# A change to a kernel

A Trainium2 kernel in Tile. Each change is traced through the code before it is run; then its result is given, and at the end why.

## The inputs

From the reference program:

~~~python
D_MODEL = 1024
BATCH = 1
SEQ = 512
DEPTH = 2
GRID_W = 64
CTX_LEN = 256
HEAD_DIM = 64
N_HEADS = D_MODEL // HEAD_DIM
HEADS_A = N_HEADS // 2
HEADS_B = N_HEADS - HEADS_A
GQA_GROUP = 4
KV_A = HEADS_A // GQA_GROUP
KV_B = HEADS_B // GQA_GROUP
WINDOW = 128
Q_BLOCK = 128
HEADS_C = D_MODEL // (2 * HEAD_DIM)
FFN_HIDDEN = ((8 * D_MODEL // 3 + 255) // 256) * 256
ROPE_THETA = 10000.0
EPS = 1e-6
NEG_INF = -1e30
N_EVEN = (DEPTH + 1) // 2
N_ODD = DEPTH // 2
EVEN_IN = (HEADS_A + 2 * KV_A + HEADS_B + 2 * KV_B) * HEAD_DIM
EVEN_OUT = (HEADS_A + HEADS_B) * HEAD_DIM
ODD_IN = 3 * 2 * HEADS_C * HEAD_DIM
ODD_OUT = HEADS_C * 2 * HEAD_DIM
kernel_name = "hybrid_dit_window_axial_diff_prefix"
_drawn_inputs = setup_inputs
def setup_inputs(seed: int = 0) -> dict:
    key = jax.random.key(seed)
    ks = jax.random.split(key, 26)
    f32 = jnp.float32
    def nrm(k, shape, s):
        return jax.random.normal(k, shape, f32) * s
    def gain(k, shape):
        return 1.0 + 0.02 * jax.random.normal(k, shape, f32)
    D, F, d = D_MODEL, FFN_HIDDEN, HEAD_DIM
    return {
        "x": nrm(ks[0], (BATCH, SEQ, D), 1.0),
        "c": nrm(ks[1], (BATCH, D), 1.0),
        "ctx": nrm(ks[2], (BATCH, CTX_LEN, D), 1.0),
        "c_ctx": nrm(ks[3], (D,), 1.0),
        "mod_w": nrm(ks[4], (DEPTH, D, 6 * D), 0.5 * D ** -0.5),
        "mod_b": nrm(ks[5], (DEPTH, 6 * D), 0.02),
        "norm_mix_w": gain(ks[6], (DEPTH, D)),
        "norm_ffn_w": gain(ks[7], (DEPTH, D)),
        "ev_w_in": nrm(ks[8], (N_EVEN, D, EVEN_IN), D ** -0.5),
        "ev_w_out": nrm(ks[9], (N_EVEN, EVEN_OUT, D), EVEN_OUT ** -0.5),
        "ev_qn_a": gain(ks[10], (N_EVEN, d)),
        "ev_kn_a": gain(ks[11], (N_EVEN, d)),
        "ev_qn_b": gain(ks[12], (N_EVEN, d)),
        "ev_kn_b": gain(ks[13], (N_EVEN, d)),
        "ev_sink_a": nrm(ks[14], (N_EVEN, HEADS_A), 0.5),
        "od_w_in": nrm(ks[15], (N_ODD, D, ODD_IN), D ** -0.5),
        "od_w_out": nrm(ks[16], (N_ODD, ODD_OUT, D), ODD_OUT ** -0.5),
        "od_qn": gain(ks[17], (N_ODD, d)),
        "od_kn": gain(ks[18], (N_ODD, d)),
        "od_lq1": nrm(ks[19], (N_ODD, d), 0.1),
        "od_lk1": nrm(ks[20], (N_ODD, d), 0.1),
        "od_lq2": nrm(ks[21], (N_ODD, d), 0.1),
        "od_lk2": nrm(ks[22], (N_ODD, d), 0.1),
        "od_subln": gain(ks[23], (N_ODD, 2 * d)),
        "ffn_w_in": nrm(ks[24], (DEPTH, D, 2 * F), D ** -0.5),
        "ffn_w_out": nrm(ks[25], (DEPTH, F, D), F ** -0.5),
    }
def setup_inputs(seed=0):
    import zlib
    import numpy as np
    out = dict(_drawn_inputs(seed))
    spreads = {}
    factors = {'norm_mix_w': 8.0,
     'norm_ffn_w': 6.625,
     'ev_qn_a': 8.0,
     'ev_kn_a': 8.0,
     'ev_qn_b': 8.0,
     'ev_kn_b': 8.0,
     'ev_sink_a': 8.0,
     'od_qn': 8.0,
     'od_kn': 8.0,
     'od_lq1': 8.0,
     'od_lk1': 8.0,
     'od_lq2': 37.516,
     'od_lk2': 8.0,
     'od_subln': 197.35}
    for name, (base, spread) in spreads.items():
        noise = np.random.default_rng([zlib.crc32(name.encode()), seed]).standard_normal(out[name].shape)
        drawn = base * np.exp(spread * noise) if base else spread * noise
        out[name] = __import__('jax').numpy.asarray(drawn.astype(out[name].dtype))
    for name, factor in factors.items():
        out[name] = (out[name] * factor).astype(out[name].dtype)
    return out
~~~

## The kernel

This version passes the check below. Parts that the changes do not touch are left out, as marked.

~~~python
import math
from contextlib import ExitStack, contextmanager
from itertools import islice
import numpy as np
import concourse.bass as bass
import concourse.tile as tile
from concourse import mybir
from concourse._compat import with_exitstack
F32 = mybir.dt.float32
F32R = mybir.dt.float32r
BF16 = mybir.dt.bfloat16
AF = mybir.ActivationFunctionType
# ... lines 13 to 16 left out
D = 1024
KT = D // P
SEQ = 512
CTX = 256
NT = (SEQ + CTX) // P
# ... lines 22 to 24 left out
FFN = 2816
# ... lines 26 to 30 left out
CTX_FIRST = (4, 5, 0, 1, 2, 3)
# ... lines 32 to 47 left out
def backbone(es: ExitStack, tc: tile.TileContext, x, c, ctx, c_ctx, mod_w, mod_b, norm_mix_w, norm_ffn_w,
# ... lines 49 to 54 left out
    keep = es.enter_context(tc.tile_pool(name="keep", bufs=1))
# ... lines 56 to 59 left out
    turn = {"acc": 0, "tr": 0, "sum": 0}
    def phase_pool(name, side="left", **kw):
        return tc.tile_pool(name=name, bufs=1, side=side, reuse_waits="tile", **kw)
    class Pool:
        def __init__(self, name, side="left", **kw):
            self.cm = phase_pool(name, side, **kw)
            self.pool = self.cm.__enter__()
        def close(self):
            self.cm.__exit__(None, None, None)
    def raw_tile(shape, name):
        return keep.tile(shape, F32, name=name, tag="raw", bufs=2)
    def acc_tile(name, n=512, one=None):
        if one is None:
            one = turn["acc"] = 1 - turn["acc"]
        return p_1.tile([P, 512], F32, name=name, tag=f"acc{one}")[:, :n]
# ... lines 75 to 81 left out
    def behind(*names):
        with ExitStack() as st:
            for name in names:
                if name in turn:
                    st.enter_context(tc.issue_after(turn[name].ins))
            yield
# ... lines 88 to 117 left out
    bcol = cp.tile([P, 2, 6, KT], F32, name="bcol")
    nc.vector.tensor_copy(bcol.rearrange("p l j k -> p (l j k)"), pb)
    s_pad = cp.tile([P, KT, 32], F32, name="s_pad")
# ... lines 121 to 128 left out
    modc = [cp.tile([P, 6, KT, 2], F32, name=f"modc{l}") for l in range(2)]
    aff = [cp.tile([P, 2, KT, 2], F32, name=f"aff{l}") for l in range(2)]
    def mod_steps(l, part, n, new_tile, pool, bank, wide=None, room=("modr", 1)):
        width, pieces = 256, 2
        c0 = part * D + n * width
        ps = p_1.tile([P, width], F32, name="mod", tag=bank) if wide is None else \
            wide.pool.tile([P, 1024], F32, name="mod", tag="sc", bufs=2)[:, :width]
        kp = KT // pieces
        for pc in range(pieces):
            w = new_tile([P, kp, width], "modw")
            nc.sync.dma_start(
                w, mod_w[l, pc * kp * P:(pc + 1) * kp * P, c0:c0 + width].rearrange("(j p) n -> p j n", p=P))
            for a in range(kp):
                k = pc * kp + a
                j = k % 4
                nc.tensor.matmul(ps[32 * j:32 * j + 32, :], s_pad[:, k, :], w[:, a, :],
                                 start=k < 4, stop=k >= 4, tile_position=(0, 32 * j))
        r = pool.tile([P, width], F32, name="modr", tag=room[0], bufs=room[1])
        turn["modr"] = nc.scalar.copy(r, ps)
        yield
        nb = width // P
        k0, k1 = n * nb, (n + 1) * nb
        pc2 = p_1.tile([P, nb, 2], F32, name="modcol", tag=bank)
        for b in range(nb):
            nc.tensor.matmul(pc2[:, b, :], r[:, b * P:(b + 1) * P], sel2, start=True, stop=True)
        add_mod(l, part, k0, k1, pc2, 2)
    def mod_chunk(*args, **kw):
        for _ in mod_steps(*args, **kw):
            pass
    def mod_stream(groups, pool, bank):
# ... lines 159 to 164 left out
        def load(g, c, pc):
            l, part, n, streams = c
            w = pool.tile([P, 4, width], F32, name="modw", tag="mw", bufs=3)
            nc.sync.dma_start(w, mod_w[l, pc * 4 * P:(pc + 1) * 4 * P, part * D + n * width:
                                       part * D + (n + 1) * width].rearrange("(j p) n -> p j n", p=P))
            raws.append((g, c, pc, w))
        def products(g, c, pc, w):
            streams = c[3]
            if not pc:
                accs[c] = [pool.tile([P, width], F32, name="ma", tag="ma", bufs=6) for _ in range(streams)]
            for i, acc in enumerate(accs[c]):
                scale = [cols[:, 8 * i + 4 * pc + k:8 * i + 4 * pc + k + 1] for k in range(4)]
                if i == 0 and (streams == 2 or c[2] % 2 == 0):
                    for k in range(4):
                        if pc or k:
                            nc.vector.scalar_tensor_tensor(acc, w[:, k], scale[k], acc, ALU.mult, ALU.add)
                        else:
                            nc.vector.tensor_scalar(acc, w[:, k], scale[k], None, ALU.mult)
# ... lines 183 to 187 left out
                if pc:
                    nc.gpsimd.tensor_add(pr[:, 0], pr[:, 0], pr[:, 1])
                    nc.gpsimd.tensor_add(acc, acc, pr[:, 0])
                else:
                    nc.gpsimd.tensor_add(acc, pr[:, 0], pr[:, 1])
            if pc and c == g[-1]:
                full.append(g)
        def sums(g):
            every = [acc for c in g for acc in accs.pop(c)]
            m = len(every)
            ps = bank_tile("modrow", [P, width])
            for j, acc in enumerate(every):
                nc.tensor.matmul(ps[32 * j:32 * j + 32, :], cst[:, C_ONE:C_ONE + 32], acc, start=True, stop=True,
# ... lines 201 to 209 left out
            for l, part, n, streams in g:
                add_mod(l, part, 2 * n, 2 * n + 2, ps[:, :, i:i + streams], streams)
                i += streams
        while pieces or raws or full or rows:
            if rows:
                for _ in rows.pop():
                    pass
            if full:
                rows.append(sums(full.pop()))
                next(rows[0])
            if len(raws) == 2 or not pieces and raws:
                with behind("evac"):
# ... lines 222 to 225 left out
    def add_mod(l, part, k0, k1, ps, streams):
        mc = modc[l][:, part, k0:k1, 0:streams]
        nc.vector.tensor_tensor(mc, ps, bc(bcol[:, l, part, k0:k1], 2, streams), ALU.add)
        if part in (1, 4):
            f = 0 if part == 1 else 1
# ... lines 231 to 234 left out
    def gate_mem(l, part, i, bank=None):
        ps = tr_tile("gps", [KT, P]) if bank is None else p_1.tile([KT, P], F32, name="gps", tag=bank)
        nc.tensor.transpose(ps, modc[l][:, part, :, i], ident)
        row = small.tile([KT, P], F32, name="grow", tag="grow", bufs=2)
        nc.vector.tensor_copy(row, ps)
        mem = gmem[l, part, i] = dram.tile([KT, P], F32, name="gmem", tag=f"gmem{l}{part}{i}")
        nc.sync.dma_start(mem, row)
    def gate_row(l, part, i, pool):
        if (l, part, i) not in gmem:
            gate_mem(l, part, i)
        g = pool.tile([P, D], F32, name=f"g{i}", tag=f"g{i}")
        with tc.issue_after(turn["load"].ins):
            nc.sync.dma_start(g, dram_rows(gmem[l, part, i].rearrange("k p -> (k p)")))
        return g
    hT = [[keep.tile([P, KT, SEQ], F32R, name=f"hT{j}", tag=f"hT{j}"), None] for j in range(2)]
    def ctx_room(shape, dtype, name):
        return [keep.tile(shape, dtype, name=f"{name}{j}", tag=f"hTc{j}") for j in range(2)]
    def open_ctx():
        for j, new in enumerate(ctx_room([P, KT, TOK - SEQ], F32R, "hTc")):
# ... lines 254 to 259 left out
    def norm_steps(t, xt, l, f, pool, tags=(("nh", 2), ("nhc", 2)), room=None, bank=tr_tile, to=None, pool_scale=False):
        i = 0 if t < NTX else 1
        h, hc = room or (pool.tile([P, KT, P], F32, name=name, tag=tag, bufs=n)
# ... lines 263 to 273 left out
        for g in range(2):
# ... lines 275 to 277 left out
            ks = slice(4 * g, 4 * g + 4)
            for k in range(4):
                kk = 4 * g + k
                sc, sh = aff[l][:, f, kk, i:i + 1], modc[l][:, 3 * f, kk, i:i + 1]
                if g:
                    nc.scalar.activation(halves[g][:, k], pt[:, k, :], AF.Identity, bias=sh, scale=sc)
                else:
                    nc.vector.tensor_scalar(halves[g][:, k], pt[:, k, :], sc, sh, ALU.mult, ALU.add)
            hi, lo = (to(j, g) if to else tile_T(j, t)[:, ks] for j in range(2))
            turn["hi"] = nc.scalar.copy(hi, halves[g])
            (nc.gpsimd if g and not pool_scale else nc.vector).tensor_sub(lo, halves[g], f32(hi))
    def norm_hT(*args, **kw):
        with tc.high_priority(300):
            for _ in norm_steps(*args, **kw):
                pass
    def unit(pool, views, shape, bufs, name, sub=None, new_tile=raw_tile):
        raw = new_tile(shape, name + "r")
# ... lines 295 to 297 left out
        hi = p_hi.tile(shape, F32R, name=name + "h", tag="whi", bufs=bufs)
        lo = p_lo.tile(shape, F32R, name=name + "l", tag="wlo", bufs=bufs)
        with behind("pool_scale"):
            nc.scalar.copy(hi, raw)
            (sub or nc.vector).tensor_sub(lo, raw, f32(hi))
        return hi, lo
    def load_x(t, back=False):
        xt = keep.tile([P, D], F32, name=f"x{t}", tag="xo", bufs=6)
        src, t0 = (out if back else x, t) if t < NTX else (ctx, t - NTX)
        nc.sync.dma_start(xt, src[0, t0 * P:(t0 + 1) * P, :])
        return xt
    def rope_tables(pool, wq, wk):
        rp = raw_tile([P, NTX, 2, HD], "rp")
        nc.sync.dma_start(rp, rope)
        w = pool.tile([P, 2, HD], F32, name="rw", tag="rw")
        nc.sync.dma_start(w[:, 0, :], dram_rows(wq))
        nc.sync.dma_start(w[:, 1, :], dram_rows(wk))
        nc.vector.tensor_scalar(w[:, 0, :], w[:, 0, :], HD ** -0.5, None, ALU.mult)
        tb = pool.tile([P, 2, NTX, 2, HD], F32, name="rt", tag="rt")
        for j in range(2):
            nc.vector.tensor_tensor(tb[:, j, :, 0, :], rp[:, :, 0, :], bc(w[:, j, :], 1, NTX), ALU.mult)
            sw = swap_pairs(w[:, j, :])
            nc.vector.tensor_tensor(tb[:, j, :, 1, :].rearrange("p t (a b) -> p t a b", b=2),
                                    rp[:, :, 1, :].rearrange("p t (a b) -> p t a b", b=2),
                                    bc(sw, 1, NTX), ALU.mult)
        return w, tb
    def head_tables(pool, wq, wk, nq, nk):
        rp = raw_tile([P, NTX, 2, HD], "rp")
        nc.sync.dma_start(rp, rope)
        n = nq + nk
        w = pool.tile([P, 2, 2, HD], F32, name="rw", tag="rw")
        nc.sync.dma_start(w[:, 0, 0, :], dram_rows(wq))
        nc.sync.dma_start(w[:, 0, 1, :], dram_rows(wk))
        nc.vector.tensor_scalar(w[:, 0, 0, :], w[:, 0, 0, :], HD ** -0.5, None, ALU.mult)
        for j in range(2):
            nc.vector.tensor_copy(w[:, 1, j, :].rearrange("p (a b) -> p a b", b=2), swap_pairs(w[:, 0, j, :]))
        tb = pool.tile([P, NTX, 2, n, HD], F32, name="rt", tag="rt")
        wc = pool.tile([P, n, HD], F32, name="rc", tag="rc")
        for j, h0, m in ((0, 0, nq), (1, nq, nk)):
            nc.vector.tensor_copy(wc[:, h0:h0 + m], bc(w[:, 0, j, :], 1, m))
            for i in range(2):
                wj = bc(bc(w[:, i, j, :], 1, m), 1, NTX)
                nc.vector.tensor_tensor(tb[:, :, i, h0:h0 + m], bc(rp[:, :, i, :], 2, m), wj, ALU.mult)
        return wc, tb
    def rotate_all(raw, h0, n, t, wc, tb, pool):
        sq = pool.tile([P, n * HD], F32, name="sq", tag="qz", bufs=2)
        nc.scalar.activation(sq, raw, AF.Square)
        ss = small.tile([P, n], F32, name="qss", tag="qss")
        nc.vector.tensor_reduce(ss, sq.rearrange("p (h d) -> p h d", d=HD), AX.X, ALU.add)
        r = rsqrt(ss, n, 1.0 / HD, "q")
        y = pool.tile([P, n, HD], F32, name="qy", tag="qy", bufs=2)
        rh = raw.rearrange("p (h d) -> p h d", d=HD)
        if t >= NTX:
            nc.vector.tensor_tensor(y, rh, wc[:, h0:h0 + n], ALU.mult)
            return y, r
        z = pool.tile([P, n, HD], F32, name="qz", tag="qz", bufs=2)
        nc.vector.tensor_tensor(z.rearrange("p h (a b) -> p (h a) b", b=2),
                                swap_pairs(raw), tb[:, t, 1].rearrange("p h (a b) -> p (h a) b", b=2), ALU.mult)
        nc.vector.tensor_tensor(y, rh, tb[:, t, 0], ALU.mult)
        nc.vector.tensor_add(y, y, z)
        return y, r
    def rotate(raw, nq, nk, t, w, tb, pool):
        n = nq + nk
        sq = pool.tile([P, n * HD], F32, name="sq", tag="qz", bufs=2)
        nc.scalar.activation(sq, raw, AF.Square)
        ss = small.tile([P, n], F32, name="qss", tag="qss")
        nc.vector.tensor_reduce(ss, sq.rearrange("p (h d) -> p h d", d=HD), AX.X, ALU.add)
        r = rsqrt(ss, n, 1.0 / HD, "q")
        y = pool.tile([P, n, HD], F32, name="qy", tag="qy", bufs=2)
        rh = raw.rearrange("p (h d) -> p h d", d=HD)
        parts = [p for p in ((0, 0, nq), (1, nq, nk)) if p[2]]
        if t >= NTX:
            for j, h0, m in parts:
                nc.vector.tensor_tensor(y[:, h0:h0 + m], rh[:, h0:h0 + m], bc(w[:, j, :], 1, m), ALU.mult)
            return y, r
        z = pool.tile([P, n, HD], F32, name="qz", tag="qz", bufs=2)
        for j, h0, m in parts:
            sn = tb[:, j, t, 1, :].rearrange("p (a b) -> p a b", b=2)
            nc.vector.tensor_tensor(z[:, h0:h0 + m].rearrange("p h (a b) -> p h a b", b=2),
                                    swap_pairs(rh[:, h0:h0 + m]), bc(sn, 1, m), ALU.mult)
# ... lines 378 to 391 stand in the diff
        eng.tensor_add(xt[:, n * 512:(n + 1) * 512], xt[:, n * 512:(n + 1) * 512], tmp)
    def split(pool, src, shape, tag, bufs):
        hi = pool.tile(shape, F32R, name=tag + "h", tag=tag + "h", bufs=bufs)
        lo = pool.tile(shape, F32R, name=tag + "l", tag=tag + "l", bufs=bufs)
        turn[tag] = nc.scalar.copy(hi, src), nc.vector.tensor_sub(lo, src, f32(hi))
        return hi, lo
    def weights0(b, wp, subs, new_tile=raw_tile, loads=((0, 1), (), (2,), (3,))):
        qc, kc, vc = ((b * 256, 512 + 64 * b, 640 + 64 * b) if b < 2 else
                      (768 + (b - 2) * 256, 1280 + 64 * (b - 2), 1408 + 64 * (b - 2)))
        for u in range(4):
            if not u:
                raws = []
            for v in loads[u]:
                raws.append(new_tile([P, 2, 384], "wir"))
                for c0, c1, s in ((0, 256, qc), (256, 320, kc), (320, 384, vc)):
                    turn["load"] = nc.sync.dma_start(
                        raws[-1][:, :, c0:c1],
                        ev_w_in[0, v * 256:(v + 1) * 256, s:s + c1 - c0].rearrange("(j p) n -> p j n", p=P))
            if not u:
                yield
            raw = raws.pop(0)
            hi, lo = (wp.tile([P, 2, 384], F32R, name=f"wi{z}", tag=f"w{z}", bufs=WBUF + 1) for z in ("hi", "lo"))
            nc.scalar.copy(hi, raw)
            subs[u % len(subs)].tensor_sub(lo, raw, f32(hi))
            yield hi, lo
    def tables0(j, tabs, wp):
        tabs[j] = rope_tables(wp, *((ev_qn_a[0], ev_kn_a[0]) if j == 0 else (ev_qn_b[0], ev_kn_b[0])))
    def in_proj0(b, ws, tabs, wp, st, later, begun={}):
        kT = st.tile([P, 2, TOK], F32R, name="kT", tag="kT")
        vv = st.tile([P, NT, HD], F32, name="vv", tag="vv")
        qs = {}
        yield qs, kT, vv
        for t in CTX_FIRST:
            ps = begun[t] if t in begun else acc_tile("inps", 384, one=int(b == 0 and t == CTX_FIRST[-1]))
            for k in range(0, KT, 2):
                if k:
                    yield
                if t in begun:
                    continue
                project(ps, t, ws, 0, 384, range(k, k + 2))
            raw = wp.tile([P, 384], F32, name="qkv", tag="qkv", bufs=2)
            nc.scalar.copy(raw, ps)
            nc.gpsimd.tensor_copy(vv[:, t, :], raw[:, 320:384])
            y, r = rotate(raw[:, 0:320], 4, 1, t, *tabs[b // 2], wp)
            nc.gpsimd.tensor_tensor(y, y, bc(r, 2, HD), ALU.mult)
            qd = wp.tile([P, 4, 2, HD], F32R, name="qd", tag="qd", bufs=2)
            nc.scalar.copy(qd[:, :, 0, :], y[:, 0:4])
            nc.vector.tensor_sub(qd[:, :, 1, :], y[:, 0:4], f32(qd[:, :, 0, :]))
            kd = wp.tile([P, 2, 2, HD], F32R, name="kd", tag="kd", bufs=2)
            kb = bc(y[:, 4, :], 1, 2)
            nc.scalar.copy(kd[:, 0], kb)
            nc.gpsimd.tensor_sub(kd[:, 1], kb, f32(kd[:, 0]))
            def turn_q(t=t, qd=qd):
                pt = tr_tile("qpt", [P, 4, P], F32R)
                for h in range(4):
                    nc.tensor.transpose(pt[:, h, :], qd[:, h].rearrange("p a d -> p (a d)"), identr)
                qt = st.tile([P, 4, P], F32R, name="qt", tag="qt", bufs=6)
                nc.scalar.copy(qt, f32(pt))
                qs[t] = qt
            def turn_k(t=t, kd=kd):
                pk = tr_tile("kpt", [P, 2, P], F32R)
                for j in range(2):
                    nc.tensor.transpose(pk[:, j, :], kd[:, j].rearrange("p a d -> p (a d)"), identr)
                nc.scalar.copy(kT[:, :, t * P:(t + 1) * P], f32(pk))
            later += [turn_q, turn_k]
            yield
    def attend0(b, t, state, o_t, sink, negsink, mp):
        qs, kT, vv = state
        isA = b < 2
        if t >= NTX:
            xt0, nx = 0, 0
        elif isA:
            xt0 = max(t - 1, 0)
            nx = min(t + 2, NTX) - xt0
        else:
            xt0, nx = 0, NTX
# ... lines 468 to 477 left out
        for hp in range(2):
            nm = small.tile([P, 2], F32, name="nm", tag="nm")
            sm = small.tile([P, 2], F32, name="sm", tag="sm")
            hs = 4 * b + 2 * hp
            for hh in range(2):
                sc = p_sc.pool.tile([P, 1024], F32, name="sc", tag="sc", bufs=2)
                q = qs[t][:, 2 * hp + hh, :]
                for s0, c0, c1, last in ((256, SEQ, TOK, True), (512, k0, k1, not masks))[:2 if nx else 1]:
                    for j in range(2):
                        nc.tensor.matmul(sc[:, s0:s0 + c1 - c0], q, kT[:, j, c0:c1], start=j == 0, stop=bool(j and last))
                for a, (kk, mk) in enumerate(masks):
                    nc.tensor.matmul(sc[:, 512 + kk * P:512 + (kk + 1) * P], identb, maskb[:, mk, :],
                                     start=False, stop=a == len(masks) - 1)
                p = Pt[2 * hp + hh]
                s = sc[:, 256:256 + n]
                c1 = slice(hh, hh + 1)
                if isA:
                    mx = small.tile([P, 1], F32, name="mx", tag="mx")
                    nc.vector.tensor_reduce(mx, s, AX.X, ALU.max)
                    nc.vector.scalar_tensor_tensor(nm[:, c1], mx, -1.0, negsink[:, hs + hh:hs + hh + 1],
                                                   ALU.mult, ALU.min)
                else:
                    nc.vector.tensor_reduce(nm[:, c1], s, AX.X, ALU.max, negate=True)
                turn["exp"] = nc.scalar.activation(p[:, :n], s, AF.Exp, bias=nm[:, c1], accum_out=sm[:, c1])
                if not hh:
                    yield
            if isA:
                es_ = small.tile([P, 2], F32, name="es", tag="es")
                nc.gpsimd.tensor_add(es_, nm, sink[:, hs:hs + 2])
# ... lines 507 to 549 left out
    def weight1(h, u, wh, sub, new_tile=raw_tile):
# ... lines 551 to 555 left out
    class Proj1:
        def __init__(self, h, ws, tabs, wp, st, qp):
            self.h, self.ws, self.wp, self.qp = h, ws, wp, qp
# ... lines 559 to 564 left out
        def sums(self, t, ps, ks):
            project(ps[:, :self.width(t)], t, self.ws, 384 - self.width(t), 384, ks)
        def finish(self, t, ps):
            n, wp, kT, qs = self.width(t), self.wp.pool, self.kT, self.qs
            m, h0 = (n - P) // HD, 0 if t < NTX else 2
            raw = wp.tile([P, 384], F32, name="qkv", tag="qkv", bufs=4)
            nc.scalar.copy(raw[:, :n], ps[:, :n])
            nc.gpsimd.tensor_copy(self.vv[:, t, :], raw[:, n - P:n])
            y, r = rotate_all(raw[:, :n - P], h0, m, t, self.wc, self.tb, wp)
            nc.gpsimd.tensor_tensor(y, y, bc(r, 2, HD), ALU.mult)
            nq = m - 2
            if nq:
                qd = wp.tile([P, 2, 2, 2, HD], F32R, name="qd", tag="qd", bufs=3)
# ... lines 578 to 580 left out
            kd = wp.tile([P, 2, 2, HD], F32R, name="kd", tag="kd", bufs=3)
# ... lines 582 to 597 left out
    def attend1(h, t, state, o_t, nlam, subln, mp):
# ... lines 599 to 602 left out
        for a in range(2):
            sc = p_sc.pool.tile([P, 1024], F32, name="sc", tag="sc", bufs=2)
            for s0, k0, k1 in ((256, SEQ, TOK), (512, 0, SEQ)):
                so = sc[:, s0:s0 + k1 - k0]
                nc.tensor.matmul(so, qs[t][:, 0, a, :], kT[:, a, k0:k1], start=True, stop=False)
                nc.tensor.matmul(so, qs[t][:, 1, a, :], kT[:, a, k0:k1], start=False, stop=True)
            s = sc[:, 256:256 + TOK]
# ... lines 610 to 645 left out
    def out_unit(raw, hi, lo, sub, pieces=1):
# ... lines 647 to 651 left out
    def out_units0(wp):
        def tile(name, dtype):
            return wp.tile([P, D], dtype, name=name, tag="w", bufs=2 * KT)
        raws = [tile("wor", F32) if k < KT - 2 else raw_tile([P, D], "wor") for k in range(KT)]
        for k, raw in enumerate(raws):
            nc.sync.dma_start(raw, ev_w_out[0, k * P:(k + 1) * P, :])
        for raw in raws:
# ... lines 659 to 662 left out
    class OutProj:
        def __init__(self, l, ws, o_t, xs):
            self.l, self.ws, self.o_t, self.xs, self.g = l, ws, o_t, xs, {}
# ... lines 666 to 668 left out
        def operand(self, t, parts=((0, 4), (4, 8)), bank=tr_tile):
# ... lines 670 to 682 left out
            if k1 == KT:
                self.xs[t] = load_x(t, True)
        def term(self, t, n, k, ps):
            hi, lo = tile_T(0, t)[:, k, :], tile_T(1, t)[:, k, :]
            a, b = (z[:, n * 512:(n + 1) * 512] for z in self.ws[k])
            nc.tensor.matmul(ps, hi, a, start=k == 0, stop=False)
            nc.tensor.matmul(ps, hi, b, start=False, stop=False)
            nc.tensor.matmul(ps, lo, a, start=False, stop=k == KT - 1)
        def added(self, t, n, ps, pool=None, add=nc.vector):
            residual(self.xs[t], ps, self.g[0 if t < NTX else 1], n, pool, add, 1)
        def sums(self, t, bank=None, pool=None, add=nc.vector, ns=range(2)):
            for n in ns:
                ps = acc_tile("ops", one=bank)
                for k in range(KT):
                    self.term(t, n, k, ps)
                self.added(t, n, ps, pool, add)
    PRODUCTS = {"P1": ("G1", "B11", 0), "P2": ("G2", "B21", 2), "P3": ("S4", "B22", 1), "P4": ("U2", "T4", 0),
# ... lines 700 to 710 left out
        for th, after in (("1", (last_norm, differences)), ("2", (None, last_difference))):
# ... lines 712 to 714 left out
    def raw_quarters():
        wide = []
        def first_raw(name):
            i = QUARTERS.index(name) % 2
            if not i:
                wide.append(raw_tile([P, 2, 4, P], "wr"))
            return wide[-1][:, i]
        return first_raw
    def gate_up_blocks(l, N, H, order, first_raw, next_raw, ring, ahead, early, tmp, deep, hid, singles, z, after, done=None):
        raw, sums, ops, psum, tmps = {}, {}, {}, {}, {}
# ... lines 725 to 732 left out
        def load(f):
            nonlocal loaded
            while loaded <= min(f, NF - 1):
                for name in QUARTERS:
                    c0 = loaded * P + (FFN if name[0] == "U" else 0)
                    u = int(name[1]) - 1
                    w = raw[loaded, name] = (first_raw if loaded == 0 else next_raw)(name)
                    turn["load"] = nc.sync.dma_start(
                        w, ffn_w_in[l, u * 512:(u + 1) * 512, c0:c0 + P].rearrange("(j p) n -> p j n", p=P))
                loaded += 1
        def source(n):
# ... lines 744 to 752 left out
            else:
                w = tr_tile("ws", [P, 4, P])
# ... lines 755 to 781 left out
        def product(f, p):
            whi, wlo = ops[f, uses(f, p)]
            if p in plain:
                b, th = f"B{p[1:]}", int(p[2]) - 1
                ps = bank(f, (int(p[0] == "U"), th))[:, :N]
                first, final = p[1] == "1", p[1] == "2"
            else:
                _, b, i = PRODUCTS[p]
                ps = bank(f, i)[:, :N]
                first, final = p in ("P1", "P2", "P5"), p in ("P2", "P3", "P4")
            for k in range(4):
                for q, (w, h) in enumerate(((whi, 0), (whi, 1), (wlo, 0))):
                    nc.tensor.matmul(ps, w[:, k, :], H[b][h][:, k, :], start=first and k == 0 and q == 0,
# ... lines 795 to 806 left out
            elif p == "P5":
                copied("s5")
            elif p == "P6":
                copied("s2")
            elif p in ("P2", "P3"):
# ... lines 812 to 815 left out
            elif p == "P7":
                tmps[f, "c2"] = bank(f, 0)[:, N:2 * N] if N <= 256 else small_tile()
                nc.vector.tensor_add(tmps[f, "c2"], ps, tmps[f, "s5"])
            elif p == "P4":
# ... lines 820 to 825 left out
            elif p[:2] == "G2":
                tmps[f, "sg"] = small_tile()
                nc.scalar.activation(tmps[f, "sg"], ps, AF.Silu)
            elif p[:2] == "U2":
# ... lines 830 to 834 left out
        while n < len(QUARTERS) + 2:
            with behind(*((after,) if n >= len(early) else ())):
                operand(n)
            n += 1
        for s in order:
# ... lines 840 to 843 left out
            for _ in range(2 if i > 2 else 0):
# ... lines 845 to 847 left out
                elif n == len(early) + ahead:
# ... lines 849 to 854 left out
    def way_out0(xs, hidm, pool, places, raws, hook, hooks, done):
        held = 2
        g = [gate_row(0, 5, i, pool) for i in range(2)]
        for p, tiles in enumerate(((4, 5, 0), (1, 2, 3))):
# ... lines 859 to 862 left out
            def ready_hid(f):
# ... lines 864 to 866 left out
                wr = raw_tile([P, D], "wdr")
# ... lines 868 to 897 left out
    def way_out1(xs, hidr, pool, places_w, places_h):
# ... lines 899 to 901 left out
        held = 4
        ready = {}
        def ready_hid(f):
            def views(raw):
                yield raw, ffn_w_out[1, f * P:(f + 1) * P, :]
            if f < len(places_w):
                raw = raw_tile([P, D], "wdr")
# ... lines 909 to 923 left out
            nc.tensor.matmul(ps, hl, a, start=False, stop=f == NF - 1, skip_group_check=True)
        g = gate_row(1, 5, 0, pool)
        for f in range(NF - held):
            ready_hid(f)
            for i in range(len(places)):
                sums(f, i)
        for f in range(NF - held, NF):
            ready_hid(f)
        for i, (t, n) in enumerate(places[:-1]):
            for f in range(NF - held, NF):
                sums(f, i)
            residual(xs[t], banks[i], g, n)
            nc.sync.dma_start(out[0, t * P:(t + 1) * P, n * 512:(n + 1) * 512], xs[t][:, n * 512:(n + 1) * 512])
        t, n = places[-1]
        for c in range(2):
            ps, cs = banks[-1][:, c * 256:(c + 1) * 256], slice(n * 512 + c * 256, n * 512 + (c + 1) * 256)
            for f in range(NF - held, NF):
                hh, hl = (z[:, t // 2, t % 2 * P:(t % 2 + 1) * P] for z in ready[f][0])
                a, b = (z[:, 2 * n + c, :] for z in ready[f][1])
                nc.tensor.matmul(ps, hh, a, start=False, stop=False, skip_group_check=True)
                nc.tensor.matmul(ps, hh, b, start=False, stop=False, skip_group_check=True)
                nc.tensor.matmul(ps, hl, a, start=False, stop=f == NF - 1, skip_group_check=True)
            nc.vector.tensor_mul(ps, ps, g[:, cs])
            nc.vector.tensor_add(xs[t][:, cs], xs[t][:, cs], ps)
            nc.sync.dma_start(out[0, t * P:(t + 1) * P, cs], xs[t][:, cs])
    class Pairs:
        def __init__(self):
            self.new = self.last = None
        def push(self, gen):
            self.flush()
            self.new, self.last = gen, self.new
            next(gen)
            if self.last:
                next(self.last)
        def step(self):
            next(self.new)
            self.flush()
        def flush(self):
            for _ in self.last or ():
                pass
            self.last = None
        def end(self):
            self.flush()
            for _ in self.new:
                pass
    class Staggered:
        def __init__(self):
            self.last = ()
        def push(self, gen):
            next(gen)
            self.flush()
            self.last = gen
        def flush(self):
            for _ in self.last:
                pass
            self.last = ()
    def start_tile(shape, name):
        return start.pool.tile(shape, F32, name=name, tag="mw", bufs=6)
    def start_mod(n):
        for part in range(2):
            mod_chunk(0, part, n, start_tile, start.pool, f"acc{part}", p_sc)
    p_sc = Pool("p_sc0", space=PSUM)
    wp = Pool("mw0", "right")
    xs = {t: load_x(t) for t in CTX_FIRST[:2]}
    start_mod(0)
    start_mod(1)
    xs.update({t: load_x(t) for t in CTX_FIRST[2:]})
    xT = start.pool.tile([P, KT, TOK], F32, name="xT")
    for t in CTX_FIRST:
        h = start.pool.tile([P, D], F32, name="nh", tag="nh", bufs=2)
        ss = small.tile([P, 1], F32, name="nss", tag="nss")
        nc.scalar.activation(h, xs[t], AF.Square, accum_out=ss)
        nc.vector.tensor_scalar(h, xs[t], rsqrt(ss, 1, 1.0 / D, "n"), None, ALU.mult)
        for g in range(2):
            pt = tr_tile("npt", [P, 4, P])
            for k in range(4):
# ... lines 1000 to 1006 stand in the diff
            nc.vector.tensor_scalar(xT[:, k, s0:s1], xT[:, k, s0:s1], aff[0][:, 0, k, i:i + 1],
                                    modc[0][:, 0, k, i:i + 1], ALU.mult, ALU.add)
        for s0, s1, ks in ((SEQ, TOK, slice(k - 1, k + 1)), (0, SEQ, slice(k, k + 1))):
            if s0 == 0 or k % 2:
# ... lines 1011 to 1044 stand in the diff
    tables0(0, tabs, wp.pool)
    start.close()
    at = Pool("mix0")
    sink = at.pool.tile([P, 8], F32, name="sink")
    nc.sync.dma_start(sink, dram_rows(ev_sink_a[0]))
    negsink = at.pool.tile([P, 8], F32, name="negsink")
    nc.vector.tensor_scalar(negsink, sink, -1.0, None, ALU.mult)
    odd = Pool("odd0")
    even = Pool("even0")
    due, made = [], 0
    proj = in_proj0(0, ws, tabs, wp.pool, even.pool, due, begun)
    state = next(proj)
    def quarters(n=1):
        nonlocal made
        for _ in range(n):
            made += 1
            while made % 4 == 0 and len(due) > 2:
                due.pop(0)()
            next(proj)
    def turned0():
        if len(due) > 2:
            due.pop(0)()
    def projected(n):
        quarters((n + 1) // 2)
        turned0()
        quarters(n // 2)
    for _ in range(2 * NT):
        quarters(2)
        turned0()
    o_t = [keep.tile([P, KT, P], F32, name=f"o{t}", tag="xo", bufs=6) for t in range(NT)]
    steps = [(b, t) for b in range(4) for t in (CTX_FIRST if b < 3 else range(NT))]
    attend, mod_runs = {}, []
    def scores0(i):
        if i not in attend:
            b, t = steps[i]
            attend[i] = attend0(b, t, state, o_t, sink, negsink, at.pool)
        next(attend[i])
    turned_all = set()
    def transposes0(i):
        if i in attend and i not in turned_all:
            if next(attend[i]):
                turned_all.add(i)
    def values0(i):
        for _ in attend.pop(i, ()):
            pass
    def mod_run(n):
        for _ in range(n):
            if mods:
                mod_runs.append(mod_steps(*mods.pop(0), raw_tile, at.pool, "acc0"))
                next(mod_runs[-1])
    def mod_ends():
        while mod_runs:
            for _ in mod_runs.pop(0):
                pass
    QUARTS = ((((2, 2),) * 6), ((2, 2),) * 6, ((2, 2), (2, 2), (4, 2), (2, 4), (2, 2), (0, 0)))
    RUNS = ((0, 0, 1, 1, 0, 1), (0, 1, 1, 1, 0, 1), (0, 1, 0, 1, 1, 1))
    units = weights0(1, wp.pool, (nc.gpsimd, nc.vector))
    next(units)
    with behind("started"):
        ws = [next(units) for _ in range(2)]
    if True:
        for i, (b, t) in enumerate(steps):
            j = i % NT
            if i == 5:
                manual = tc.manual_schedule(engines={mybir.EngineType.PE})
                manual.__enter__()
            if j == 0 and b < 3:
                ws += units
                proj = in_proj0(b + 1, ws, tabs, wp.pool, (even if b % 2 else odd).pool, due)
                nxt = next(proj)
            if j == 4 and b < 2:
                units = weights0(b + 2, wp.pool, (nc.gpsimd, nc.vector))
                next(units)
            if b < 3:
                n = QUARTS[b][j]
                scores0(i)
# ... lines 1121 to 1127 left out
                if j == 0 and b == 1:
                    tables0(1, tabs, wp.pool)
# ... lines 1130 to 1132 left out
                if j == 4 and b < 2:
                    ws = [next(units) for _ in range(2)]
# ... lines 1135 to 1144 left out
            if t == 0:
# ... lines 1146 to 1156 left out
                wp.close()
                even.close()
                wp = Pool("w0", "right")
                opa = Pool("opa", "right")
                xs = [None] * NT
                units = out_units0(wp.pool)
                ws = [next(units)]
                oproj = OutProj(0, ws, o_t, xs)
# ... lines 1165 to 1167 left out
            if t < 3:
                with behind("exp"):
                    ws += islice(units, 1)
                transposes0(i - 1)
                scores0(i)
                with behind("exp"):
                    ws += islice(units, t - 1)
                transposes0(i - 1)
                scores0(i)
                with behind("exp"):
                    ws += islice(units, 1)
                scores0(i)
            else:
                scores0(i)
                with behind("exp"):
                    ws += units
# ... lines 1184 to 1188 left out
                if t == 4:
                    room = [z[:, 0] for z in ctx_room([P, 1, KT, P], F32, "nroom")]
# ... lines 1191 to 1193 left out
            if t > 3:
                for _ in norm_steps(t - 4, xs[t - 4], 0, 1, None, room=room):
                    pass
# ... lines 1197 to 1215 left out
        with behind("exp"):
            nc.scalar.activation(small.tile([P, 1], F32, name="nss", tag="nss"), neghalf[:, 0:1], AF.Silu)
        norms = {}
        def norm0(t):
            h = wide[:, :D].rearrange("p (k c) -> p k c", c=P)
            c0 = (t if t >= nh_tiles else NT - 1) * P - half
            to = {"to": lambda j, g: b2[g][j][:, :, c0:c0 + P]} if t >= nh_tiles else {}
            norms[t] = norm_steps(t, xs[t], 0, 1, None, room=(h, [z[:, :, c0:c0 + P] for z in rh]),
                                  bank=tr_tile if t < NT - 1 else z_tile, **to)
            with tc.high_priority(300):
                if t < NT - 1:
                    for _ in norms[t]:
                        pass
                else:
                    next(norms[t])
# ... lines 1231 to 1240 left out
    wp.close()
# ... lines 1242 to 1247 left out
    rows4 = [z.rearrange("p k c -> p (k c)") for z in ctx_room([P, KT, TOK - SEQ], F32R, "hTt")]
# ... lines 1249 to 1252 left out
    def last_norm():
        with tc.high_priority(300):
            for _ in norms[NT - 1]:
                pass
# ... lines 1257 to 1286 left out
    groups = [[(l, part, n + a, 2) for a in range(2)] for l, part in parts for n in (0, 2)]
    groups.append([(1, 2, n, 1) for n in range(4)])
    streams = {}
    def mod_hook():
        if not streams:
            streams[0] = mod_stream(groups, mods0[0].pool, lambda: "acc1")
        if next(streams[0], True):
# ... lines 1294 to 1298 left out
    if True:
# ... lines 1300 to 1308 left out
        wlo = Pool("wlo", "right")
        whi = Pool("whi", "right")
# ... lines 1311 to 1313 left out
        def finish_norm(t):
            def call():
                with tc.high_priority(300):
                    for _ in late_norms[t]:
                        pass
            return call
        def done0(t, n):
# ... lines 1321 to 1324 left out
            if t in (4, 5, 0):
                late_norms[t] = norm_steps(t, xs[t], 1, 0, out0.pool, (("nh", 2), ("nhc", 1)))
                with tc.high_priority(300):
                    next(late_norms[t])
# ... lines 1329 to 1331 left out
        turn["pass"] = 0
        streams[1] = mod_stream([[(1, part, n, 1) for n in range(4)] for part in (3, 4, 5)], mods1.pool,
                                lambda: ("acc1", None)[turn["pass"]])
        def mod_hook1(p, f):
            turn["pass"] = p
            if f % 10 < 9 if p == 0 else f > 7:
                next(streams[1], None)
        ws1 = []
        def small_loads():
            with behind("load"):
                ws1.append(lambda_rows(cp))
        def early_weight(u):
# ... lines 1344 to 1346 left out
            return lambda: ws1.append(weight1(0, u, (whi.pool, wlo.pool), nc.gpsimd, room))
# ... lines 1348 to 1355 left out
    wp = Pool("mw1", "right")
    wh = (whi.pool, wlo.pool)
# ... lines 1358 to 1360 left out
    at = Pool("mix1")
    states = [Pool(f"state{i}") for i in range(3)]
    state = []
    late = []
    count = 0
    def new_head(ws):
        h = len(state)
        state.append(Proj1(h, ws, tabs, wp, states[(7 - h) % 3].pool, at.pool))
    def halves():
        for h in range(1, 8):
            new_head([weight1(h, u, wh, nc.gpsimd) for u in range(4)])
            for t in CTX_FIRST:
# ... lines 1373 to 1375 left out
                state[h].sums(t, ps, range(4, KT))
                late.append((count + 5, state[h].finish(t, ps)))
                yield t
    todo = halves()
    def step():
        nonlocal count
        t = next(todo, None)
        count += 1
        return t
    def turned(always=False):
        if late and (always or late[0][0] <= count):
            late.pop(0)[1]()
    def last_norm0(t):
        h, hc = (raw_tile([P, KT, P], "nhc") if t == 2 and i else keep.tile([P, KT, P], F32, name="nh", tag="xo", bufs=6)
                 for i in range(2))
        with tc.high_priority(300):
            for _ in norm_steps(t, xs[t], 1, 0, None, room=(h, hc), pool_scale=True):
                pass
    if True:
        new_head(ws1)
        first = state[0]
        banks = {t: acc_tile("inps") for t in CTX_FIRST[:2]}
        for t in (0, 2):
            two = p_sc.pool.tile([P, 2, 512], F32, name="inps", tag="sc", bufs=2)
            banks.update({t + a: two[:, a, :] for a in range(2)})
        def ready(t):
            late.append((0, first.finish(t, banks[t])))
        for t in CTX_FIRST[:2]:
            first.sums(t, banks[t], range(KT))
            ready(t)
            last_norm0(t - 3)
        first.sums(0, banks[0], range(4))
        last_norm0(3)
        first.sums(0, banks[0], range(4, KT))
        ready(0)
        for u in range(4):
            for t in range(1, NTX):
                first.sums(t, banks[t], range(2 * u, 2 * u + 2))
# ... lines 1414 to 1422 left out
        with behind("load"):
# ... lines 1424 to 1431 left out
        def scores(i):
            h, t = divmod(i, NTX)
            attend[i] = attend1(h, t, state[h], o_t, nlam, subln, at.pool)
            next(attend[i])
        def transposed(i):
            next(attend[i])
        def values(i):
            if i in attend:
                for _ in attend.pop(i):
                    pass
        last = 8 * NTX - 5
        ws, raws = [], []
        def wo(hi, lo, sub=nc.vector, pieces=1):
            with behind("exp"):
                ws.append(out_unit(raws.pop(0), hi, lo, sub, pieces))
        def wo_raw(raw=None):
            raws.append(out_load(len(ws) + len(raws), raw_tile([P, D], "wor") if raw is None else raw))
        for i in range(last - 1):
# ... lines 1450 to 1463 left out
            elif i in (23, 24):
# ... lines 1465 to 1467 left out
            elif i == 25:
                opa, oproj = None, OutProj(1, ws, o_t, xs)
                wo(*(keep.tile([P, D], F32R, name="wo", tag="xo", bufs=6) for _ in range(2)), nc.gpsimd, 4)
# ... lines 1471 to 1473 left out
        def part(*ks):
            if ks[0] == 0:
                part.ps = acc_tile("ops", one=0)
            for k in ks:
                oproj.term(0, 0, k, part.ps)
            if ks[-1] == KT - 1:
                oproj.added(0, 0, part.ps, opa.pool, nc.gpsimd)
        def acc1(name, shape):
            return acc_tile(name, one=1).rearrange("p (k c) -> p k c", c=P)
        def wo1():
            wo(*(wp.pool.tile([P, D], F32R, name="wo", tag="wo", bufs=10) for _ in range(2)),
               *((nc.gpsimd, 4) if len(ws) in (3, 4, 6) else (nc.vector, 1)))
# ... lines 1486 to 1488 left out
        part(0)
        while late:
            turned(True)
        values(last - 2)
        wp.close()
        wt.close()
        whi.close()
        wlo.close()
        states[2].close()
        wp = Pool("w1", "right")
        for _ in range(3):
            wo_raw(wp.pool.tile([P, D], F32, name="wor", tag="wor", bufs=3))
# ... lines 1501 to 1505 left out
        part(1, 2)
# ... lines 1507 to 1511 left out
        part(3)
# ... lines 1513 to 1517 left out
        part(4)
# ... lines 1519 to 1522 left out
        part(5)
# ... lines 1524 to 1526 left out
        part(6)
        oproj.operand(0, ((7, 8),), acc1)
        two = p_sc.pool.tile([P, 2, 512], F32, name="ops", tag="sc", bufs=2)
# ... lines 1530 to 1533 left out
        part(7)
# ... lines 1535 to 1537 left out
        for k in range(6, KT):
# ... lines 1539 to 1548 left out
        def slot(name, pool, shape=(P, 4, SEQ), dtype=F32):
            return pool.pool.tile(list(shape), dtype, name=name, tag="hid", bufs=3)
        with behind("exp"):
            nc.scalar.activation(small.tile([P, 1], F32, name="nss", tag="nss"), neghalf[:, 0:1], AF.Silu)
        rh = [slot(f"rawh{kh}", low) for kh in range(2)]
        first = [slot("first0", low, (P, 4, 4, P), F32R)]
        def normed(t, stop=None):
            if t not in norms:
                nh = opa.pool.tile([P, KT, P], F32, name="nh", tag="nh", bufs=2) if t < 3 else \
                    keep.tile([P, KT, P], F32, name="nh", tag="hTc0")
                norms[t] = norm_steps(t, xs[t], 1, 1, None, room=(nh, [z[:, :, t * P:(t + 1) * P] for z in rh]),
                                      bank=tr_tile if t < 3 else z_tile)
            with tc.high_priority(300):
                if stop:
                    next(norms[t])
                else:
                    for _ in norms[t]:
                        pass
# ... lines 1567 to 1578 left out
    wp.close()
# ... lines 1580 to 1582 left out
    first.append(slot("first1", high, (P, 4, 4, P), F32R))
# ... lines 1584 to 1590 left out
    tc2 = ctx_room([P, KT, TOK - SEQ], F32R, "hTt")
# ... lines 1592 to 1613 left out
    early = [(z[:, 2 * j], z[:, 2 * j + 1]) for z in first for j in range(2)]
# ... lines 1615 to 1626 left out
    manual.__exit__(None, None, None)
# ... lines 1628 to 1680 left out
~~~

## The check

Each version is built for the chip and then run in the instruction-level simulator with its race detector on. The run must end, and the outputs must be finite and agree with the reference within bounds. A version can fail by a data race, a semaphore race, a deadlock, NaN or inf, wrong values, a read of memory that it has not written, or a refusal by the build. The simulator fills memory that was never written with NaN and refuses most reads of bytes that still belong to an earlier tile. Tile gives a tile its slot at its first write; tiles of one tag take their slots in the order in which the code first writes them, while other ready work may be reordered; a deadlock over slots is found when the kernel is built.

## Change 1, to the kernel above

~~~diff
--- before.py
+++ after.py
@@ -378,14 +378,12 @@
             nc.vector.tensor_tensor(y[:, h0:h0 + m], rh[:, h0:h0 + m], bc(tb[:, j, t, 0, :], 1, m), ALU.mult)
         nc.vector.tensor_add(y, y, z)
         return y, r
-    def project(ps, t, ws, c0, c1, ks=range(KT)):
+    def project(ps, t, ws, c0, c1, ks=range(KT), terms=((0, 0), (0, 1), (1, 0))):
         hs = [tile_T(j, t) for j in range(2)]
         for k in ks:
-            whi, wlo = ws[k // 2]
-            a, b = whi[:, k % 2, c0:c1], wlo[:, k % 2, c0:c1]
-            nc.tensor.matmul(ps, hs[0][:, k, :], a, start=k == 0, stop=False)
-            nc.tensor.matmul(ps, hs[0][:, k, :], b, start=False, stop=False)
-            nc.tensor.matmul(ps, hs[1][:, k, :], a, start=False, stop=k == KT - 1)
+            for j, z in terms:
+                nc.tensor.matmul(ps, hs[j][:, k, :], ws[k // 2][z][:, k % 2, c0:c1], start=(k, j, z) == (0, 0, 0),
+                                 stop=(k, j, z) == (KT - 1, 1, 0))
     def residual(xt, ps, g, n, pool=None, eng=nc.vector, rb=2):
         tmp = ps if pool is None else pool.tile([P, 512], F32, name="rtmp", tag="rtmp", bufs=rb)
         nc.vector.tensor_mul(tmp, ps, g[:, n * 512:(n + 1) * 512])
@@ -1000,7 +998,12 @@
                 nc.tensor.transpose(pt[:, k, :], h[:, (4 * g + k) * P:(4 * g + k + 1) * P], ident)
             nc.scalar.copy(xT[:, 4 * g:4 * g + 4, t * P:(t + 1) * P], pt)
     start_mod(2)
-    units = weights0(0, wp.pool, (nc.vector,), start_tile, ((0, 1, 2), (), (), (3,)))
+    late = [mod_steps(0, part, 3, (raw_tile, start_tile)[part], start.pool, f"acc{part}") for part in range(2)]
+    manual = tc.manual_schedule(engines={mybir.EngineType.PE})
+    manual.__enter__()
+    for g in late:
+        next(g)
+    units = weights0(0, wp.pool, (nc.vector,), start_tile, ((0, 1, 2, 3), (), (), ()))
     next(units)
     def modulated(k):
         for i, (s0, s1) in ((1, (SEQ, TOK)), (0, (0, SEQ))):
@@ -1011,34 +1014,30 @@
                 hi, lo = (cols_T(j, s0, s1)[:, ks, :] for j in range(2))
                 turn["started"] = nc.scalar.copy(hi, xT[:, ks, s0:s1])
                 (nc.gpsimd if s0 else nc.vector).tensor_sub(lo, xT[:, ks, s0:s1], f32(hi))
-    ws, begun = [], {}
+    ws, begun, first = [], {}, CTX_FIRST[:4]
     for k in range(6):
         modulated(k)
         if k % 2:
             with behind("modr"):
                 ws += islice(units, 1)
-    late = [mod_steps(0, part, 3, (raw_tile, start_tile)[part], start.pool, f"acc{part}") for part in range(2)]
-    manual = tc.manual_schedule(engines={mybir.EngineType.PE})
-    manual.__enter__()
     for i in range(0, 4, 2):
         sc = p_sc.pool.tile([P, 1024], F32, name="inps", tag="sc", bufs=2)
-        begun[CTX_FIRST[i]], begun[CTX_FIRST[i + 1]] = sc[:, :384], sc[:, 512:896]
-    for k in range(0, 6, 2):
-        for t in CTX_FIRST[:4]:
-            project(begun[t], t, ws, 0, 384, range(k, k + 2))
-            if (k, t) == (4, CTX_FIRST[0]):
-                for g in late:
-                    next(g)
-            elif (k, t) == (4, CTX_FIRST[1]):
-                for g in late:
-                    for _ in g:
-                        pass
+        begun[first[i]], begun[first[i + 1]] = sc[:, :384], sc[:, 512:896]
+    for t in first:
+        project(begun[t], t, ws, 0, 384, range(2), ((0, 0), (1, 0)))
+        if t == first[0]:
+            for g in late:
+                for _ in g:
+                    pass
+    for t in first:
+        project(begun[t], t, ws, 0, 384, range(2), ((0, 1),))
     for k in range(6, KT):
         modulated(k)
-    with behind("started"):
+    with behind("modr"):
         ws += units
-    for t in CTX_FIRST[:4]:
-        project(begun[t], t, ws, 0, 384, range(6, KT))
+    for k in range(2, KT, 2):
+        for t in first:
+            project(begun[t], t, ws, 0, 384, range(k, k + 2))
     manual.__exit__(None, None, None)
     mods = [(0, part, n) for part in (2, 3, 4) for n in range(4)]
     tabs = {}
~~~

### Trace

1. The diff, hunk by hunk.
 - `project`: gains `terms`; flags become tuple comparisons; operands are `ws[k // 2][z]`.
 - After `start_mod(2)`: the two `late` generators are built and advanced once, and the manual PE order opens, all before the units. Touches PSUM tags `acc0`/`acc1`, SBUF tags `raw`, `mw`, `modr`.
 - `weights0` loads: `(0, 1, 2, 3)` at once; four `wir` tiles on tag `mw`.
 - `first = CTX_FIRST[:4]`; the old `late` and `manual` lines go.
 - Products: k 0..1 with terms (0,0),(1,0) per tile, the ends of `late` after `first[0]`, then term (0,1), then k 2..7. Touches the two `sc` tiles.
 - The last `ws += units` moves from `behind("started")` to `behind("modr")`.

2. `project` flags. Default terms run (0,0), (0,1), (1,0), the old order. `start` holds only at k=0, j=0, z=0, the first product. `stop` holds only at k=7, j=1, z=0, the last. In the old code `start=k == 0` was on the first product alone and `stop=k == KT - 1` on the third alone. `ws[k // 2]` is the pair `hi, lo`, so z=0 is hi and z=1 is lo. Default callers keep the same stream.

3. Split terms. For tile 4, k=0 gives (0,0) with start and then (1,0); k=1 gives two more; term (0,1) comes later for k=0,1 without start; k=2..7 follow, and k=7 (1,0) stops. That is 3 x 8 = 24 products. Could another tile's start clear these bits? `sc[:, :384]` is bytes 0..1535 and `sc[:, 512:896]` bytes 2048..3583, so each group has its own 2 KiB bank. The Trainium skill's PSUM page limits a start's clearing to the written bank and quadrants. The sums therefore stay intact.

4. Tag `mw`, six slots. `start_mod` uses have their readers before this point. `late` part 1 takes two tiles of [P, 4, 256], 4096 bytes each; the units take four of [P, 2, 384], 3072 bytes each. Two plus four is six, so the weight loads need nothing released by other units. Part 0 uses two `raw` tiles, whose readers are its own matmuls. No block here.

5. Tag `modr`. `mod_steps(l, part, n, new_tile, pool, bank, wide=None, room=("modr", 1))` gets no `room` from `late`, so `r = pool.tile([P, width], F32, name="modr", tag=room[0], bufs=room[1])` has one slot in `start.pool` for both generators.
 - First `next(g)`: PE products of part 0 into `acc0`, then the ACT copy into r0.
 - Second `next(g)`: PE products of part 1 into `acc1`, then the ACT copy into r1. Its slot is r0's.
 r0's last reader is `nc.tensor.matmul(pc2[:, b, :], r[:, b * P:(b + 1) * P], sel2, ...)`, after the yield of part 0. The r1 copy therefore waits for part 0's column matmuls. Those are traced later, in the product loop.

6. What does PE run before those column matmuls? The manual schedule now opens before `next(g)`, so PE keeps code order: part 0 products, part 1 products, `project(begun[4], 4, ws, 0, 384, range(2), ((0, 0), (1, 0)))`, then for `t == first[0]` part 0's column matmuls, then part 1's. In the old code a project for (k, t) == (0..4, ...) also preceded them, so the position alone does not settle the question. What matters is what that project needs.

7. Operands of that project. It reads `ws[0][0]`, the hi tile of unit 0, for k=0 and k=1. That tile is written in `weights0` by `nc.scalar.copy(hi, raw)`, traced when `ws += islice(units, 1)` runs at k=1 inside `with behind("modr"):`. It also reads the hT columns for tiles 4, k=0,1, written by `modulated(0)` and `modulated(1)` outside that block; they depend on `xT`, `aff` and `modc` for k=0,1, filled by `start_mod(0)`, which covers k 0..1. Nothing there depends on `late`.

8. What is `turn["modr"]` at that moment? `turn["modr"] = nc.scalar.copy(r, ps)` is set in every `mod_steps`. In the old code the last such call before the k loop was in `start_mod(2)`, whose generators run to the end one after another, so its copy waited for nothing later. Now both `late` generators have been advanced, and the value is the r1 copy. `behind` enters `tc.issue_after(turn[name].ins)`, which adds an ordering edge from each instruction traced on that engine to the named one. Both are ACT instructions, so the hi copy of unit 0 must follow the r1 copy.

9. The circle, followed once.
 - ACT copy of unit 0's hi waits for the ACT copy into r1 (edge of step 8).
 - The r1 copy waits for r0's slot, so for PE's column matmuls of part 0 (step 5).
 - Those matmuls follow the project of tile 4 in PE's fixed order (step 6).
 - That project reads unit 0's hi (step 7), which waits for the first item.
 Can the scheduler leave by another order? PE is manual, the ACT edge is explicit, the tag has one slot, and tiles of one tag are written first in code order. The reverse, r1 before r0, would not help. Each link holds on every schedule.

10. Was the old arrangement free of this? There the hi copies of units 0..2 were traced before `next(g)` on `late`, behind `start_mod(2)`'s copy; unit 3 was behind `"started"`, an `xT` copy. The r1 copy waited for PE's part 0 columns, and the project before them (k=4,5, tile 4) needed only unit 2, already free. No circle, which matches its passing.

11. Remaining places. `modulated(6)` and `modulated(7)` read `aff`/`modc` for k=6,7, written by part 0 and 1's `add_mod` with n=3, k0=6; both generators are finished in the product loop before the code of `modulated(6)`, so those reads have writers. The last `ws += units` yields unit 3 behind the same r1 copy; its consumers at k=6,7 come after the columns in PE order, so it adds no separate circle. `first` is later not needed under its old meaning before new assignments; `late` is rebound to `[]` before `new_head` work.

12. Weighing. The flags, banks and `mw` slots hold. The one fault is the circle of step 9 among the single `modr` slot, the manual PE order and the `behind("modr")` edge, now pointing at the second `late` copy. It is certain and arises while the schedule and slots are worked out, before any value is computed. The forecast is a deadlock, found when the kernel is built.

Verdict before the run: it deadlocks (chance of passing: 4 in 100).

### Result

The version deadlocked.

~~~text
DeadlockException: Deadlock detected!
Tile rw_1918 (needed by I-1919, InstDMACopy from kernel.py::313) is waiting for a slot of tag 'rw' (without tag= or offset=, a tile's tag is its name) of pool 'mw0' (bufs=1); all of that tag's slots are held by rw_578.
Tile modr_394 (needed by I-395, InstTensorCopy from kernel.py::147) is waiting for a slot of tag 'modr' (without tag= or offset=, a tile's tag is its name) of pool 'start' (bufs=1); all of that tag's slots are held by modr_379.
Tile wir_862 (needed by I-863, InstDMACopy from kernel.py::405) is waiting for a slot of tag 'raw' of pool 'keep' (bufs=2); all of that tag's slots are held by wir_846, wir_850.
If the tiles on a line above must be live at the same time, raise bufs= for their tag or give some of them another tag.
  line 1675, in kernel: with _tile.TileContext(nc, schedule_with_timeline_sim=True) as tc:
~~~

## Trying a fix

Step 9 found it: modr_394, the second `late` row, waits in pool `start` with bufs=1 for modr_379, the first. The rw_1918 and wir_862 waits lie further on. A repair must supply two row slots; tag `nh` has two, finished with after the opening norms.

~~~diff
--- before.py
+++ after.py
@@ -999,5 +999,6 @@
             nc.scalar.copy(xT[:, 4 * g:4 * g + 4, t * P:(t + 1) * P], pt)
     start_mod(2)
-    late = [mod_steps(0, part, 3, (raw_tile, start_tile)[part], start.pool, f"acc{part}") for part in range(2)]
+    late = [mod_steps(0, part, 3, (raw_tile, start_tile)[part], start.pool, f"acc{part}", room=("nh", 2))
+            for part in range(2)]
     manual = tc.manual_schedule(engines={mybir.EngineType.PE})
     manual.__enter__()
~~~

Both rows now take slots of `nh`, whose last `h` tiles are released by transposes traced before the manual order. The second copy then needs only part 1's products, so the edge from unit 0's hi copy closes no circle. Each row is 1024 bytes in a 4096-byte slot, so the pool does not grow. The remaining risk is a later fault that this block hid, such as slot order on `mw` or `raw`; the counts printed make it small. Chance of passing: 86 in 100.

The patched version passed the check.

The run confirms that with both `late` rows in tag `nh` the version is built and passes; it was not run on a chip. The patch cures the fault and keeps the whole change. It gives up some independence: the forecast's "needs only part 1's products" is false, since each `late` copy also waits for an `nh` slot, so for transposes of an opening norm's `h`. The sentence that a repair must supply two row slots is too strict: by the printed code, placing the unit copies behind `start_mod(2)`'s copy, as before the change, would also break the circle. That repair was not run.

## Why change 1 failed

A copy placed behind an anchor inherits all that the anchor waits for. It must not feed work that fixed PE order puts before the matmuls which free the slot that the anchor waits for. The rule comes from the single slot, the manual order and the `behind` edge together. Before the change the same `behind("modr")` was safe: `late` was advanced after units 0 to 2 were traced, so the name still meant `start_mod(2)`'s copy.

On a chip. The build stops while the instructions are being ordered, so no program exists and nothing reaches a chip.

The trace in hindsight. The forecast was right. Step 9 decided it by joining steps 5 to 8. The message confirms the blocked slot; the other links rest on printed code, and the patched version passed with the `behind("modr")` edges and PE order unchanged, once the two rows no longer shared one slot.

Step 10 is false in describing the old order: "the project before them (k=4,5, tile 4) needed only unit 2". The column matmuls ran at `(k, t) == (4, CTX_FIRST[1])`, so k=4,5 of tiles 4 and 5 preceded them, besides k=0 to 3 of all four tiles; units 0, 1 and 2 were needed. Its conclusion stands, because those three copies were tied to an earlier `modr` copy.

Step 7 is false in one detail: `modulated(0)` writes no hT columns of tile 4. Under `if s0 == 0 or k % 2:` the context columns for k=0 and 1 are both written by `modulated(1)`. They still do not depend on `late`, so the circle is the same.

To carry over. When a change moves code that reassigns a named ordering anchor such as `turn["modr"]`, recheck which instruction each later `behind` of that name now means, and whether that instruction waits for a slot freed only after the work placed behind it.
